# A change to a kernel

A Trainium2 kernel in raw Bass. Each change is traced through the code before it is run; then its result is given, and at the end why.

## The inputs

From the reference program:

~~~python
D_MODEL = 2048
BATCH = 1
SEQ = 256
DEPTH = 2
N_MIXERS = 2
N_ATTN_LAYERS = (DEPTH + 1) // 2
N_SSM_LAYERS = DEPTH // 2
N_HEADS = 16
HEAD_DIM = D_MODEL // N_HEADS
DILATED_GROUPS = ((128, 1), (512, 4), (2048, 16))
N_DGROUPS = len(DILATED_GROUPS)
ATTN_BLOCK = 128
QK_COLS = N_DGROUPS * N_HEADS * HEAD_DIM
V_COLS = N_HEADS * HEAD_DIM
ATTN_IN_COLS = 2 * QK_COLS + V_COLS
SSM_GROUP = 16
SSM_NGROUPS = D_MODEL // SSM_GROUP
SSM_STATE = 64
STEP_MIN = 0.001
STEP_MAX = 0.1
D_FF = 5632
CONV_W = 3
EPS = 1e-6
kernel_name = "hybrid_dilated_attn_s5_convffn_adaln"
~~~

The reference program's inputs, by name, type and shape:

~~~text
x: float32 [1, 256, 2048]
c: float32 [1, 2048]
ada_w: float32 [2, 2048, 12288]
ada_b: float32 [2, 12288]
norm1_g: float32 [2, 2048]
norm2_g: float32 [2, 2048]
attn_w_in: float32 [1, 2048, 14336]
attn_w_out: float32 [1, 2048, 2048]
ssm_w_in: float32 [1, 2048, 2048]
ssm_log_step: float32 [1, 128]
ssm_a_re: float32 [1, 128, 64]
ssm_a_im: float32 [1, 128, 64]
ssm_b_re: float32 [1, 128, 64, 16]
ssm_b_im: float32 [1, 128, 64, 16]
ssm_c_re: float32 [1, 128, 16, 64]
ssm_c_im: float32 [1, 128, 16, 64]
ssm_d: float32 [1, 2048]
ssm_w_gate: float32 [1, 2048, 2048]
ssm_w_out: float32 [1, 2048, 2048]
ffn_w_up: float32 [2, 2048, 11264]
ffn_conv_w: float32 [2, 3, 11264]
ffn_conv_b: float32 [2, 11264]
ffn_w_down: float32 [2, 5632, 2048]
final_norm_g: float32 [2048]
~~~

## The kernel

This version passes the check below. Parts that the changes do not touch are left out, as marked.

~~~python
import math
from contextlib import ExitStack
import numpy as np
import concourse.bass as bass
from concourse import mybir
F32 = mybir.dt.float32
F32R = mybir.dt.float32r
I32 = mybir.dt.int32
ALU = mybir.AluOpType
ACT = mybir.ActivationFunctionType
AX = mybir.AxisListType
P = 128
D = 2048
T = 256
KT = D // P
HEADS = 16
GROUPS = ((128, 1), (512, 4), (2048, 16))
NG = len(GROUPS)
SCALE = P ** -0.5
F = 5632
FB = F // P
HALF = FB // 2
EPS = 1e-6
SG, SC, SP_ = 128, 16, 64
TILES = SG * SP_ // P
NEG = -1e30
PIECE = 8
HI_FIRST, LO_FIRST = 4, 2
# ... lines 29 to 34 stand in the diff
TABS = 8
class Stream:
    def __init__(self, name, base, blocks_before, slots, uses, count, pieces, ring, tight, ada):
        self.base, self.block0, self.count, self.pieces = base, blocks_before, count, pieces
        self.name, self.ring, self.tight, self.slots, self.ada = name, ring, tight, slots, ada
        self.length = len(pieces)
        self.blocks = pieces[-1][0] + 1
        self.uses = list(uses)
        assert self.length % ring == 0 and self.length % LAG == 0 and base % LAG == 0
        assert self.blocks % 2 == 0 and blocks_before % 2 == 0
        self.end_of = [max(j for j, p in enumerate(pieces) if p[0] == b) for b in range(self.blocks)]
    def number(self, i, j):
        return self.base + i * self.length + j
    def block(self, i, b):
        return self.block0 + i * self.blocks + b
    def landed(self, i, j):
        return (i * (self.length // self.ring) + self.uses[j % self.ring] + j // self.ring + 1) * 16
def plan():
    streams, uses, base, blocks = {}, [0] * RAW, 0, 0
    last_ring = RAW
    two = [(0, PIECE, False), (PIECE, PIECE, True)]
    down = [(0, 8, False), (8, 7, False), (15, 7, True)]
    def add(name, count, nblocks, parts, ring=RAW, ada=None):
# ... lines 58 to 72 left out
    add("down0a", 2, 8, down, ada=(1, 5, spread(16, 21)))
    add("up0b", 3, 12, two, ada=(1, 7, spread(16, 21)))
    add("up0b_end", 1, 8, two)
    add("down0b", 2, 8, down, ada=(1, 10, spread(16, 21)))
    add("ssm_in", 4, 4, two, ring=S5_RAW)
    add("gate", 4, 4, two, ring=S5_RAW)
    add("ssm_out", 4, 4, two)
    for h in "ab":
        add("up1" + h, 5, 8, two)
# ... lines 82 to 88 stand in the diff
                step(i, j)
            if not first:
                for f in late.get(j + length, ()):
                    f(i - 1)
            for f in late.get(j, ()):
                f(i)
    body(0, True)
    if count - peel_last > 1:
        with eng.Fori(1, count - peel_last) as i:
# ... lines 98 to 103 stand in the diff
                f(count - 1)
def wait(eng, sem, value):
    if not isinstance(value, int) or value > 0:
        eng.wait_ge(sem, value)
def build(nc, a, out):
    st = plan()
    ctx = ExitStack()
    with ctx:
        def sb(name, shape, dt=F32):
            return ctx.enter_context(nc.sbuf_tensor(name, [P, *shape], dt))
        def bank(name, shape):
# ... lines 115 to 122 stand in the diff
        ada = sb("ada", [ADA, MODW])
        acc = sb("acc", [MODW])
        work = sb("work", [5888])
        ident = sb("ident", [P])
        mean_w = sb("mean_w", [P])
        rstd = sb("rstd", [T])
        meansq, newton = sb("meansq", [T])[:], sb("newton", [T])[:]
        square = sb("square", [T])
        sumsq = sb("sumsq", [T])
        mod = sb("mod", [2, 12 * MODB])
        mod_b = sb("mod_b", [2, 12 * MODB])
# ... lines 134 to 197 left out
        proj = [bank("proj0", [512]), bank("proj1", [512])]
# ... lines 199 to 203 left out
        mod_ps = pmisc[:, 256:256 + MODB]
        norm_ps = pout[:, 0:T]
        bu_ps = [ps1[:, 0:512], ps1[:, 512:1024], pturn, pout]
        y_ps = [ps0, pmisc]
        ef_d = nc.dram_tensor("ef_d", [TILES, P, 96], F32, kind="Internal").ap()
# ... lines 209 to 214 stand in the diff
        hi_ready, lo_ready, piece_done, block_out = sem("hi_ready"), sem("lo_ready"), sem("piece_done"), sem("block_out")
        cs_ready = sem("cs_ready")
        ada_scaled, ada_added, ada_used = sem("ada_scaled"), sem("ada_added"), sem("ada_used")
        mod_summed, mod_ready = sem("mod_summed"), sem("mod_ready")
        prep_link, prep_done = sem("prep_link"), sem("prep_done")
        ef_out, cw_out = sem("ef_out"), sem("cw_out")
        sq_made, sumsq_made, mean_ready = sem("sq_made"), sem("sumsq_made"), sem("mean_ready")
        norm_link, norm_full, norm_hi, norm_lo = sem("norm_link"), sem("norm_full"), sem("norm_hi"), sem("norm_lo")
        scores_done, v_turned, s_biased, max_found, max_ready = (
            sem("scores_done"), sem("v_turned"), sem("s_biased"), sem("max_found"), sem("max_ready"))
        exp_done, v_ready, rden_ready, mix_link, mix_ready = (
            sem("exp_done"), sem("v_ready"), sem("rden_ready"), sem("mix_link"), sem("mix_ready"))
        p_turned, p_copied, pv_done, o_hi, o_lo = (
            sem("p_turned"), sem("p_copied"), sem("pv_done"), sem("o_hi"), sem("o_lo"))
        rel_in = sem("rel_in")
        taps_in = sem("taps_in")
        conv0, conv1, silu_ready, gated_ready, act_hi, act_lo = (
            sem("conv0"), sem("conv1"), sem("silu_ready"), sem("gated_ready"), sem("act_hi"), sem("act_lo"))
        ef_in_s = [sem("ef_in_s0"), sem("ef_in_s1")]
        tab_link, tab_made, y_tile = sem("tab_link"), sem("tab_made"), sem("y_tile")
        tab_out = [sem("tab_out0"), sem("tab_out1")]
        tabs_in = [sem(f"tabs_in{q}") for q in range(TABS)]
        bc_in = [sem("bc_in0"), sem("bc_in1")]
        cc_in = [sem("cc_in0"), sem("cc_in1")]
        c_made = sem("c_made")
        b_made, bu_done, bu_copied, rot_done, zin_added, scanned, xs_done = (
            sem("b_made"), sem("bu_done"), sem("bu_copied"), sem("rot_done"), sem("zin_added"),
            sem("scanned"), sem("xs_done"))
        ypre_done, gelu_done, g_hi, g_lo = (
            sem("ypre_done"), sem("gelu_done"), sem("g_hi"), sem("g_lo"))
        gf_ready, gm_ready, gg_hi, gg_lo = (
            sem("gf_ready"), sem("gm_ready"), sem("gg_hi"), sem("gg_lo"))
        out_ready, out_done = sem("out_ready"), [sem("out_done0"), sem("out_done1")]
# ... lines 248 to 258 left out
        block = ctx.enter_context(nc.Block())
        @block.sync
        def _(sp):
# ... lines 262 to 266 left out
            for n in range(64):
# ... lines 268 to 271 left out
                sp.dma_start(ada[:, n % ADA, :], a["ada_w"][0, m % KT, 2 * (n % 2) + m // KT]).then_inc(
# ... lines 273 to 279 left out
            def weights(name, src):
                s = st[name]
                def load(i, j):
                    blk, k0, nk, _ = s.pieces[j]
                    n = s.number(i, j)
                    ahead = s.tight if isinstance(i, int) else s.ring
                    wait(sp, lo_ready, n - ahead + 1)
                    sp.dma_start(raw[:, j % s.ring, 0:nk * P], src(i, blk)[:, k0 * P:(k0 + nk) * P]).then_inc(
                        raw_in[j % s.ring], 16)
                    if s.ada:
                        layer, part0, when = s.ada
                        for k in when.get(j, ()):
                            if isinstance(n, int) and s.base + j == 0 and k == 0:
                                sp.wait_ge(ada_added, 2 * KT)
                                sp.wait_ge(ada_used, 2 * KT)
                            part = ada_part_done(name) + i
                            sp.wait_ge(ada_used, 32 + KT * (part - 4) + k - ADA + 1)
# ... lines 297 to 299 left out
            def ffn(layer):
                w = a["w_up"][layer]
                d = a["w_down"][layer]
                for half, h in enumerate("ab"):
# ... lines 304 to 307 left out
                    done = u0 + pairs * n.count
# ... lines 309 to 314 left out
            weights("gate", lambda i, b: a["ssm_w_gate"][4 * i + b])
            weights("ssm_out", lambda i, b: a["ssm_w_out"][4 * i + b])
# ... lines 317 to 319 left out
                sp.dma_start(out[:, 4 * q:4 * q + 4, :], hf[:, q % 2]).then_inc(out_done[q % 2], 16)
            for q in range(2):
                sp.wait_ge(out_done[q], 32)
        @block.scalar
# ... lines 324 to 329 stand in the diff
                    act.wait_ge(raw_in[j % s.ring], s.landed(i, j))
                    wait(act, piece_done, s.number(i, j) - LAG + 1)
                    nc.scalar.activation(w_hi[:, j % LAG, 0:nk * P], raw[:, j % s.ring, 0:nk * P],
                                         ACT.Copy).then_inc(hi_ready, 1)
# ... lines 334 to 337 left out
            def root(number):
                act.wait_ge(norm_link, 10 * number + 2)
                nc.scalar.activation(rstd[:], meansq, ACT.Sqrt).then_inc(root_ready, 1)
            def norm(number):
                root(number)
                for q in range(4):
# ... lines 344 to 350 stand in the diff
                if m == 0:
                    act.wait_ge(cs_ready, 1)
                nc.scalar.activation(ada[:, n % ADA, :], ada[:, n % ADA, :], ACT.Copy,
                                     scale=cs[:, m % KT:m % KT + 1]).then_inc(ada_scaled, 1)
            norm(0)
            act.wait_ge(norm_lo, 4)
# ... lines 357 to 363 stand in the diff
                    if m < 6:
                        wait(act, scores_done, head if (hl, m) == (1, 5) else head - 1)
                        dst = qk[:, hl, m, :]
                    else:
                        wait(act, v_turned, head)
                        dst = v_t
                    block_ready(s, i, 7 * hl + m)
                    nc.scalar.activation(dst, proj[(7 * hl + m) % 2][:, 0:T], ACT.Copy).then_inc(block_out, 1)
                return f
            def exponentials(hl):
                def f(i):
                    head = 2 * i + hl
                    act.wait_ge(max_ready, head + 1)
                    nc.scalar.activation(s0, s0, ACT.Exp, bias=small[:, 2:3], scale=SCALE,
                                         accum_out=small[:, 4:5]).then_inc(exp_done, 1)
                    nc.scalar.activation(s1, s1, ACT.Exp, bias=small[:, 3:4], scale=SCALE,
                                         accum_out=small[:, 5:6]).then_inc(exp_done, 1)
                    act.wait_ge(v_turned, head + 1)
                    wait(act, pv_done, head)
                    nc.scalar.activation(v_sb, pmisc[:, 0:2 * P].rearrange("p (a b) -> p a b", a=2),
                                         ACT.Copy).then_inc(v_ready, 1)
                return f
            def copy_p(hl):
                def f(i):
                    head = 2 * i + hl
                    act.wait_ge(p_turned, head + 1)
                    wait(act, pv_done, head)
                    nc.scalar.activation(p_t, pturn[:, 0:3 * P],
                                         ACT.Copy).then_inc(p_copied, 1)
                return f
            def out_high(hl):
                def f(i):
                    head = 2 * i + hl
                    act.wait_ge(pv_done, head + 1)
                    nc.scalar.activation(a_hi[:, head, :], pout[:, 0:T], ACT.Copy).then_inc(o_hi, 1)
                return f
            for hl in range(2):
                for m in range(7):
                    late.setdefault(14 * hl + 2 * m + 5, []).append(evacuate(hl, m))
                late.setdefault(14 * hl + 14 + 9, []).append(exponentials(hl))
                late.setdefault(14 * hl + 14 + 13, []).append(copy_p(hl))
                late.setdefault(14 * hl + 14 + 18, []).append(out_high(hl))
# ... lines 406 to 412 stand in the diff
                        def f(i):
                            t0 = TAB0[name] + i * per + q
                            if isinstance(i, int) and q == 0 and name != "attn_out":
                                act.wait_ge(act_lo, HALF if name == "down0a" else FB)
                            wait(act, tab_link, 2 * t0)
                            act.dma_start(ef_in[:, 0:4], ef_d[bass.ds(t0, 4)].rearrange("t p (a b) -> p t a b", b=16)
                                          ).then_inc(ef_in_s[0], 16)
                        return f
                    def store(q):
                        def f(i):
                            t = TAB0[name] + i * per + q
                            act.wait_ge(tab_made, t + 1)
                            act.dma_start(tab_d[t], tab_o[:, q % 2, :]).then_inc(tab_out[q % 2], 16)
# ... lines 426 to 431 left out
            def up(name, layer):
# ... lines 433 to 435 left out
                def tap2(pl, side):
                    def f(i):
                        pair = pair0 + i * (s.blocks // 2) + pl
                        fb = f0 + i * (s.blocks // 2) + pl
                        block_ready(s, i, 2 * pl + side)
                        wait(act, gated_ready, pair - 1)
                        nc.scalar.activation(conv[:, pl % 2, side, :], proj[side][:, 0:T], ACT.Identity,
                                             bias=tap_b[:, fb, side:side + 1],
                                             scale=taps[:, fb, side, 2:3]).then_inc(conv0, 1)
                        if side == 1:
                            act.wait_ge(block_out, s.block(i, 2 * pl) + 1)
                            nc.scalar.activation(silu[:, pl % 2, :], conv[:, pl % 2, 0, :], ACT.Silu).then_inc(silu_ready, 1)
                    return f
                def act_high(pl):
                    def f(i):
                        pair = pair0 + i * (s.blocks // 2) + pl
                        dst = pair0 % HALF + i * (s.blocks // 2) + pl
# ... lines 453 to 459 stand in the diff
                    late.setdefault(4 * pl + 9, []).append(act_high(pl))
                run_steps(act, s.count, s.length, high(s), late,
                          done=HI_FIRST * (name in ("up0a", "up1a")))
            def load_taps(layer):
                act.dma_start(taps, a["conv_w"][layer]).then_inc(taps_in, 16)
                act.dma_start(tap_b, a["conv_b"][layer]).then_inc(taps_in, 16)
            def ffn(layer):
                act.wait_ge(taps_in, 32 * (layer + 1))
                for h in "ab":
                    up(f"up{layer}{h}", layer)
                    up(f"up{layer}{h}_end", layer)
                    plain(f"down{layer}{h}")
            act.wait_ge(o_lo, HEADS)
# ... lines 473 to 484 left out
            def load_table(t, q):
                wait(act, xs_done, 2 * (t - TABS + 1))
                act.dma_start(tabs[q], tab_d[t].rearrange("p (a b) -> p a b", a=2)).then_inc(tabs_in[q], 16)
            def load_b(n, b):
                wait(act, b_made, n - 1)
                act.dma_start(b_cur[:, b], a["ssm_b"][n]).then_inc(bc_in[b], 16)
            def load_c(n, b):
                wait(act, c_made, n - 1)
                act.dma_start(c_cur[:, b], cw_d[:, bass.ds(n * 4, 4), :].rearrange("p t (a b) -> p t a b", a=2)
                              ).then_inc(cc_in[b], 16)
            for n in range(2):
                load_b(n, n)
                load_c(n, n)
# ... lines 498 to 504 stand in the diff
                    block_ready(s, i, b)
                    if b < 2:
                        wait(act, ypre_done, n - 3)
                    nc.scalar.activation(u[:, b, :], proj[b % 2][:, 0:T], ACT.Copy).then_inc(block_out, 1)
                    if b < 2 or not isinstance(i, int) or i < s.count - 1:
                        load_b(n + 2, b % 2)
                return f
            def take_bu(tl):
                def f(i):
                    t = 16 * i + tl
                    act.wait_ge(bu_done, t + 1)
                    wait(act, rot_done, 2 * (t - 1))
                    if tl == 2:
                        wait(act, g_lo, 4 * i - 1)
                    nc.scalar.activation(bu[:, tl % 2, 0:2, :], bu_ps[tl % 4][:, :].rearrange("p (a b) -> p a b", a=2),
                                         ACT.Copy).then_inc(bu_copied, 1)
                    nc.scalar.activation(bu[:, tl % 2, 2, :], bu_ps[tl % 4][:, 0:T],
                                         ACT.Copy, scale=-1.0).then_inc(bu_copied, 1)
# ... lines 523 to 527 left out
            def gelu(b):
                def f(i):
                    n = 4 * i + b
                    act.wait_ge(ypre_done, n + 1)
                    if b:
                        act.wait_ge(g_lo, n)
                    nc.scalar.activation(geluo[:, b % 2, :], ypre[:, b % 2, :], ACT.Gelu_apprx_tanh).then_inc(gelu_done, 1)
                    act.wait_ge(gelu_done, n + 1)
                    nc.scalar.activation(a_hi[:, n, :], geluo[:, b % 2, :], ACT.Copy).then_inc(g_hi, 1)
                return f
            for b in range(4):
                late.setdefault(2 * b + 5, []).append(take_u(b))
                for q in range(4):
                    late.setdefault(2 * b + 6 + q // 2, []).append(take_bu(4 * b + q))
# ... lines 542 to 548 stand in the diff
                    block_ready(s, i, b)
                    wait(act, gm_ready, n - 1)
                    nc.scalar.activation(sig[:, b % 2, :], proj[b % 2][:, 0:T], ACT.Sigmoid).then_inc(block_out, 1)
                return f
            def gate_high(b):
                def f(i):
                    n = 4 * i + b
                    act.wait_ge(gm_ready, n + 1)
                    nc.scalar.activation(h_hi[:, n, :], gmul[:, b % 2, :], ACT.Copy).then_inc(gg_hi, 1)
# ... lines 558 to 562 left out
            act.wait_ge(gg_lo, KT)
# ... lines 564 to 570 left out
        def _(dve):
            V = nc.vector
            links, adds = [0], [0]
            def link(ins):
                links[0] += 1
                ins.then_inc(prep_link, 1)
# ... lines 577 to 593 left out
            def add_piece(slot, k, done):
# ... lines 595 to 597 left out
                else:
                    dve.wait_ge(ada_used, done)
# ... lines 600 to 611 left out
            def take_mod(layer, part, done):
                dve.wait_ge(mod_summed, done)
                cols = bass.ds(part * MODB, MODB)
                V.tensor_tensor(mod[:, layer, cols], mod_ps, mod_b[:, layer, cols], ALU.add).then_inc(mod_ready, 1)
            def low(s):
                def f(i, j):
                    _, _, nk, _ = s.pieces[j]
                    dve.wait_ge(hi_ready, s.number(i, j) + 1)
                    V.tensor_tensor(w_lo[:, j % LAG, 0:nk * P], raw[:, j % s.ring, 0:nk * P],
                                    w_hi[:, j % LAG, 0:nk * P].bitcast(F32), ALU.subtract).then_inc(lo_ready, 1)
# ... lines 622 to 632 left out
            def take_parts(s, late):
                if s.ada:
                    layer, part0, _ = s.ada
                    before = ada_part_done(s.name)
# ... lines 637 to 639 left out
            R = lambda k: prep[:, k, :]
            lr, li, ls, step, m1, m2, m3, cos, sin, cre, cim, m4, pr, pi = (R(k) for k in range(14))
# ... lines 642 to 718 left out
            def norm(number, mod_layer, shift, after):
# ... lines 720 to 724 left out
                else:
                    V.scalar_tensor_tensor(out=hscale[:], in0=mod[:, mod_layer, shift + KT:shift + 2 * KT], scalar=1.0,
                                           in1=gains[:, number, :], op0=ALU.add, op1=ALU.mult).then_inc(norm_link, 1)
                V.tensor_scalar(meansq, norm_ps, EPS, None, ALU.add).then_inc(norm_link, 1)
                dve.wait_ge(root_ready, number + 1)
# ... lines 730 to 739 left out
                for q in range(4):
                    if q >= 2:
                        if shift is None:
                            dve.wait_ge(out_done[q % 2], 16)
                        else:
                            dve.wait_ge(norm_lo, 4 * number + q - 1)
# ... lines 746 to 759 left out
            def softmax(hl):
                def f(i):
# ... lines 762 to 765 left out
                    wait(dve, p_turned, head)
# ... lines 767 to 778 left out
            def denominators(hl):
                def f(i):
                    head = 2 * i + hl
                    dve.wait_ge(exp_done, 2 * head + 2)
                    wait(dve, mix_ready, 2 * head)
                    V.reciprocal(small[:, 6:8], small[:, 4:6]).then_inc(rden_ready, 1)
                return f
            def out_low(hl):
                def f(i):
                    head = 2 * i + hl
                    dve.wait_ge(o_hi, head + 1)
                    V.tensor_tensor(a_lo[:, head, :], pout[:, 0:T], a_hi[:, head, :].bitcast(F32),
                                    ALU.subtract).then_inc(o_lo, 1)
                return f
            for hl in range(2):
                late.setdefault(14 * hl + 14 + 7, []).append(softmax(hl))
                late.setdefault(14 * hl + 14 + 11, []).append(denominators(hl))
                late.setdefault(14 * hl + 14 + 18, []).append(out_low(hl))
            take_parts(s, late)
            run_steps(dve, s.count, s.length, low(s), late)
            def residual(name, layer, gate):
                s = st[name]
                late = {}
                dve.wait_ge(mod_ready, 12 if layer == 0 else 24)
# ... lines 803 to 809 stand in the diff
                    return f
                for b in range(s.blocks):
                    late.setdefault(s.end_of[b] + 4, []).append(add(b))
                take_parts(s, late)
                run_steps(dve, s.count, s.length, low(s), late)
            def up(name, layer):
# ... lines 816 to 819 left out
                def taps10(pl, side):
                    def f(i):
# ... lines 822 to 832 left out
                        if side == 1:
                            dve.wait_ge(block_out, s.block(i, 2 * pl + 1) + 1)
                            dve.wait_ge(silu_ready, pair + 1)
                            wait(dve, act_lo, pair - 1)
# ... lines 837 to 842 left out
                run_steps(dve, s.count, s.length, low(s), late,
                          done=LO_FIRST * (name in ("up0a", "up1a")))
# ... lines 845 to 858 left out
            def widen_b(b):
                def f(i):
                    n = 4 * i + b
                    dve.wait_ge(bc_in[b % 2], 16 * (2 * i + b // 2 + 1))
                    wait(dve, bu_done, 4 * (n - 1))
                    for g in range(2):
                        ins = V.tensor_scalar(b_wide[:, b % 2, :, g * SP_:(g + 1) * SP_], b_cur[:, b % 2],
                                              halves[:, 2 + g:3 + g], None, ALU.mult)
                    ins.then_inc(b_made, 1)
                return f
            def widen_c(b):
                def f(i):
                    n = 4 * i + b
                    dve.wait_ge(cc_in[b % 2], 16 * (2 * i + b // 2 + 1))
                    wait(dve, y_tile, 4 * (n - 1))
                    for g in range(2):
                        V.tensor_scalar(c_wide[:, b % 2, :, 0:2, g * SC:(g + 1) * SC], c_cur[:, b % 2],
                                        halves[:, g:g + 1], None, ALU.mult)
                        ins = V.tensor_scalar(c_wide[:, b % 2, :, 2, g * SC:(g + 1) * SC], c_cur[:, b % 2, :, 0, :],
                                              halves[:, g:g + 1], -1.0, ALU.mult, ALU.mult)
                    ins.then_inc(c_made, 1)
                return f
            def scan(tl):
                def f(i):
                    t = 16 * i + tl
                    p, q = tl % 2, tl % TABS
                    if tl == 0:
                        wait(dve, gelu_done, 4 * i - 1)
# ... lines 887 to 899 left out
                def f(i):
                    n = 4 * i + b
                    dve.wait_ge(y_tile, 4 * n + 4)
                    if b:
                        wait(dve, gelu_done, n)
                    V.scalar_tensor_tensor(out=ypre[:, b % 2, :], in0=u[:, b, :], scalar=dskip[:, bass.ds(n, 1)],
                                           in1=y_ps[b % 2][:, 0:T], op0=ALU.mult, op1=ALU.add).then_inc(ypre_done, 1)
# ... lines 907 to 916 left out
            def gate(b):
                def f(i):
                    n = 4 * i + b
                    dve.wait_ge(block_out, s.block(i, b) + 1)
                    dve.wait_ge(gf_ready, n + 1)
                    wait(dve, gg_lo, n - 1)
                    V.tensor_tensor(gmul[:, b % 2, :], gfull[:, b % 2, :], sig[:, b % 2, :], ALU.mult).then_inc(gm_ready, 1)
# ... lines 924 to 933 left out
        def _(pool):
# ... lines 935 to 970 left out
                def f(i):
                    head = 2 * i + hl
                    pool.wait_ge(rden_ready, head + 1)
                    for n, v in ((0, s0), (1, s1)):
                        G.tensor_tensor(v[:, 0, :], v[:, 0, :], v[:, 1, :], ALU.add).then_inc(mix_link, 1)
                        pool.wait_ge(mix_link, 4 * head + 2 * n + 1)
                        G.tensor_tensor(v[:, 0, :], v[:, 0, :], v[:, 2, :], ALU.add).then_inc(mix_link, 1)
                        pool.wait_ge(mix_link, 4 * head + 2 * n + 2)
                        G.tensor_tensor(v[:, 0, :], v[:, 0, :], small[:, 6 + n:7 + n].broadcast_to([P, P + n * P]),
                                        ALU.mult).then_inc(mix_ready, 1)
# ... lines 981 to 988 left out
                    def f(i):
                        k = i * s.blocks + b
                        pool.wait_ge(block_out, s.block(i, b) + 1)
                        square_step(k, norm_number)
# ... lines 993 to 1019 left out
            def up(name):
# ... lines 1021 to 1023 left out
                def low_act(pl):
                    def f(i):
                        pair = pair0 + i * (s.blocks // 2) + pl
                        dst = pair0 % HALF + i * (s.blocks // 2) + pl
                        pool.wait_ge(act_hi, pair + 1)
                        G.tensor_tensor(a_lo[:, dst, :], gated[:, pl % 2, :], a_hi[:, dst, :].bitcast(F32),
                                        ALU.subtract).then_inc(act_lo, 1)
# ... lines 1031 to 1045 left out
            def rotate(tl):
                def f(i):
                    t = 16 * i + tl
                    p, q = tl % 2, tl % TABS
                    pool.wait_ge(tabs_in[q], 16 * (16 // TABS * i + tl // TABS + 1))
                    pool.wait_ge(bu_copied, 2 * t + 2)
                    wait(pool, scanned, 2 * (t - 1))
                    G.tensor_tensor(zin[:, p], bu[:, p, 0:2, :], tabs[q][:, 0, :].unsqueeze(1).broadcast_to([P, 2, T]),
                                    ALU.mult).then_inc(rot_done, 1)
                    G.tensor_tensor(zin2[:, p], bu[:, p, 1:3, :], tabs[q][:, 1, :].unsqueeze(1).broadcast_to([P, 2, T]),
                                    ALU.mult).then_inc(rot_done, 1)
                return f
            def g_low(b):
                def f(i):
                    n = 4 * i + b
                    pool.wait_ge(g_hi, n + 1)
                    G.tensor_tensor(a_lo[:, n, :], geluo[:, b % 2, :], a_hi[:, n, :].bitcast(F32),
                                    ALU.subtract).then_inc(g_lo, 1)
# ... lines 1064 to 1071 left out
            def whole(b):
                def f(i):
                    n = 4 * i + b
                    wait(pool, gm_ready, n - 1)
                    G.tensor_tensor(gfull[:, b % 2, :], a_hi[:, n, :].bitcast(F32), a_lo[:, n, :].bitcast(F32),
                                    ALU.add).then_inc(gf_ready, 1)
                return f
            def gate_low(b):
                def f(i):
                    n = 4 * i + b
                    pool.wait_ge(gg_hi, n + 1)
                    G.tensor_tensor(h_lo[:, n, :], gmul[:, b % 2, :], h_hi[:, n, :].bitcast(F32),
                                    ALU.subtract).then_inc(gg_lo, 1)
                return f
            for b in range(4):
                late.setdefault(2 * b + 4, []).append(whole(b))
                late.setdefault(2 * b + 7, []).append(gate_low(b))
            run_steps(pool, s.count, s.length, lambda i, j: None, late)
            residual("ssm_out", 3)
            norm(3)
            ffn(1, 4)
# ... lines 1093 to 1099 stand in the diff
                    if k0 == 0:
                        wait(pe, block_out, s.block(i, b) - 1)
# ... lines 1102 to 1115 stand in the diff
                wait(pe, mod_ready, done)
                for c in range(MODB):
                    ins = mm(mod_ps[:, c:c + 1], v[:, c * P:(c + 1) * P], ones[:, 0:1], start=True, stop=True)
                ins.then_inc(mod_summed, 1)
            def sum_parts(s, late):
                if s.ada:
                    before = ada_part_done(s.name)
                    def f(i):
                        if s.name == "qkv":
                            pe.wait_ge(v_ready, 2 * i + 1)
                        sum_part(acc, before + i, (ada_used, 2 * KT + KT * (before + i - 4) + KT))
                    late.setdefault(s.length - 3, []).append(f)
            def norm(number):
                pe.wait_ge(sumsq_made, KT * (number + 1))
                mm(norm_ps, mean_w[:], sumsq[:], start=True, stop=True).then_inc(mean_ready, 1)
            def h_ready(number):
# ... lines 1132 to 1137 stand in the diff
            sum_part(acc, 3, (ada_used, 2 * KT))
            norm(0)
            s = st["qkv"]
            late = {}
            def scores(hl):
                def f(i):
                    head = 2 * i + hl
                    pe.wait_ge(block_out, 7 * head + 7)
                    wait(pe, s_biased, 2 * head)
                    for g in range(NG):
                        mm(ps0[:, g * P:(g + 1) * P], qk[:, hl, g, 0:P], qk[:, hl, NG + g, 0:P], start=True, stop=True)
                    for g in range(NG):
                        ins = mm(ps1[:, g * T:(g + 1) * T], qk[:, hl, g, P:T], qk[:, hl, NG + g, :], start=True, stop=True)
                    ins.then_inc(scores_done, 1)
                    wait(pe, v_ready, head)
                    pe.wait_ge(mod_ready, 4 + i + hl)
                    for b in range(2):
                        ins = nc.tensor.transpose(pmisc[:, b * P:(b + 1) * P], v_t[:, b * P:(b + 1) * P], ident[:])
                    ins.then_inc(v_turned, 1)
                return f
            def turn(hl):
                def f(i):
                    head = 2 * i + hl
                    pe.wait_ge(mix_ready, 2 * head + 2)
                    wait(pe, p_copied, head)
                    for c, v in enumerate((s0[:, 0, :], s1[:, 0, 0:P], s1[:, 0, P:T])):
                        ins = nc.tensor.transpose(pturn[:, c * P:(c + 1) * P], v, ident[:])
                    ins.then_inc(p_turned, 1)
                return f
            def values(hl):
                def f(i):
                    head = 2 * i + hl
                    pe.wait_ge(p_copied, head + 1)
                    pe.wait_ge(v_ready, head + 1)
                    wait(pe, o_lo, head)
                    mm(pout[:, 0:T], v_sb[:, 0, :], p_t[:, 0:T], start=True, stop=False)
                    mm(pout[:, P:T], v_sb[:, 1, :], p_t[:, T:T + P], start=False, stop=True).then_inc(pv_done, 1)
                return f
            for hl in range(2):
                late.setdefault(14 * hl + 14 + 3, []).append(scores(hl))
# ... lines 1178 to 1196 stand in the diff
            s = st["ssm_in"]
            late = {}
            def b_u(tl):
                def f(i):
                    t = 16 * i + tl
                    b, q = divmod(tl, 4)
                    if q == 0:
                        pe.wait_ge(b_made, 4 * i + b + 1)
                        pe.wait_ge(block_out, s.block(i, b) + 1)
                    wait(pe, bu_copied, 2 * (t - 3))
                    rows = slice(32 * q, 32 * q + 32)
                    for ri in range(2):
                        ins = mm(bu_ps[tl % 4][:, ri * T:(ri + 1) * T], b_wide[rows, b % 2, ri, :], u[rows, b, :],
                                 start=True, stop=True)
                    ins.then_inc(bu_done, 1)
                return f
            def c_x(tl):
                def f(i):
# ... lines 1215 to 1217 left out
                    if q == 0:
                        pe.wait_ge(c_made, n + 1)
                        if b != 1:
                            wait(pe, ypre_done, n - 1)
                    if tl == 2:
                        wait(pe, ypre_done, 4 * i)
                    pe.wait_ge(xs_done, 2 * t + 2)
                    o = y_ps[b % 2][32 * q:32 * q + 32, 0:T]
                    for k, part in enumerate((0, 1, 1, 2)):
                        ins = mm(o, c_wide[:, b % 2, q, part, :], xs[:, tl % 2, k, :], start=(k == 0), stop=(k == 3))
                    ins.then_inc(y_tile, 1)
                return f
            for b in range(4):
                for q in range(4):
# ... lines 1232 to 1240 stand in the diff
_OUT = (P, KT, T)
def kernel(**inputs):
    import concourse.bacc as _bacc
    from concourse.bass_utils import run_bass_kernel_spmd as _run
    v = {k: np.asarray(x) for k, x in inputs.items()}
    cols = lambda m: m.reshape(*m.shape[:-1], -1, P)
    blocks = lambda w: w.reshape(w.shape[0] // P, P, w.shape[1] // P, P).transpose(2, 1, 0, 3)
# ... lines 1248 to 1280 left out
    arrays["rel"] = np.where(seen, -dist, NEG).astype(np.float32)
    slope = 2.0 ** (-8.0 * np.arange(1, HEADS + 1) / HEADS) / SCALE
    arrays["slopes"] = np.tile(slope.astype(np.float32), (P, 1))
    p = np.arange(P)
# ... lines 1285 to 1291 stand in the diff
        aps[name] = nc.dram_tensor("in_" + name, m.shape, F32, kind="ExternalInput").ap()
    aps["ada_w"] = aps["ada_w"].rearrange("l (k p) (h n) -> l k h p n", p=P, n=MODW)
    out = nc.dram_tensor("out", _OUT, F32, kind="ExternalOutput").ap()
    build(nc, aps, out)
    r = _run(nc, [maps], core_ids=[0])
    return r.results[0]["out"].transpose(1, 0, 2).reshape(D, T).T[None]
~~~

## The check

Each version is built for the chip and then run in the instruction-level simulator with its race detector on. The run must end, and the outputs must be finite and agree with the reference within bounds. A version can fail by a data race, a semaphore race, a deadlock, NaN or inf, wrong values, a read of memory that it has not written, or a refusal by the build. The simulator fills memory that was never written with NaN and refuses most reads of bytes that still belong to an earlier tile.

## Change 1, to the kernel above

~~~diff
--- before.py
+++ after.py
@@ -29,6 +29,7 @@
 LAG = 4
 RAW = 8
 S5_RAW = 4
+FOLD_AT = 3
 MODW = 1024
 MODB = MODW // P
 ADA = 4
@@ -82,7 +83,7 @@
         add(f"up1{h}_end", 1, 4, two)
         add("down1" + h, 2, 8, down)
     return streams
-def run_steps(eng, count, length, step, late, peel_last=False, done=0):
+def run_steps(eng, count, length, step, late, peel_last=False, done=0, last=None):
     def body(i, first):
         for j in range(length):
             if not first or j >= done:
@@ -98,6 +99,8 @@
             body(i, False)
     if peel_last:
         body(count - 1, False)
+    if last:
+        last(count - 1)
     for due in sorted(late):
         if due >= length:
             for f in late[due]:
@@ -115,8 +118,11 @@
             return ctx.enter_context(nc.psum_tensor(name, [P, *shape], F32))
         def sem(name):
             return ctx.enter_context(nc.semaphore(name))
-        h_hi, h_lo = sb("h_hi", [KT, T], F32R), sb("h_lo", [KT, T], F32R)
-        a_hi, a_lo = sb("a_hi", [HALF, T], F32R), sb("a_lo", [HALF, T], F32R)
+        h_hl, a_hl = sb("h_hl", [2, KT, T], F32R), sb("a_hl", [2, HALF, T], F32R)
+        h_hi, h_lo = h_hl[:, 0], h_hl[:, 1]
+        a_hi, a_lo = a_hl[:, 0], a_hl[:, 1]
+        tail = sb("tail", [2, T], F32R)
+        ident_r = sb("ident_r", [P], F32R)
         w_hi, w_lo = sb("w_hi", [LAG, PIECE * P], F32R), sb("w_lo", [LAG, PIECE * P], F32R)
         x = sb("x", [KT, T])
         raw = sb("raw", [RAW, PIECE * P])
@@ -209,6 +215,7 @@
         tab_d = nc.dram_tensor("tab_d", [TILES, P, 512], F32, kind="Internal").ap()
         cw_d = nc.dram_tensor("cw_d", [P, TILES, 2 * SC], F32, kind="Internal").ap()
         consts_in, ones_ready = sem("consts_in"), sem("ones_ready")
+        ident_ready, tail_ready, folded = sem("ident_ready"), sem("tail_ready"), sem("folded")
         x_in, root_ready = sem("x_in"), sem("root_ready")
         raw_in = [sem(f"raw_in{s}") for s in range(RAW)]
         ada_in = [sem(f"ada_in{s}") for s in range(ADA)]
@@ -324,6 +331,7 @@
         def _(act):
             act.wait_ge(consts_in, 16 * 10)
             nc.scalar.activation(cs[:], cs[:], ACT.Silu).then_inc(cs_ready, 1)
+            nc.scalar.activation(ident_r[:], ident[:], ACT.Copy).then_inc(ident_ready, 1)
             def high(s):
                 def f(i, j):
                     _, _, nk, _ = s.pieces[j]
@@ -344,7 +352,18 @@
                     act.wait_ge(norm_full, 16 * number + 4 * q + 4)
                     nc.scalar.activation(h_hi[:, 4 * q:4 * q + 4, :], hf[:, q % 2], ACT.Copy).then_inc(norm_hi, 1)
             def block_ready(s, i, b):
-                act.wait_ge(piece_done, s.number(i, s.end_of[b]) + 1)
+                act.wait_ge(folded, s.block(i, b) + 1)
+            def take_tails(s):
+                def take(b):
+                    def f(i):
+                        act.wait_ge(piece_done, s.number(i, s.end_of[b]) + 1)
+                        wait(act, folded, s.block(i, b) - 1)
+                        nc.scalar.activation(tail[:, b % 2, :], proj[b % 2][:, T:2 * T], ACT.Copy).then_inc(tail_ready, 1)
+                    return f
+                late = {}
+                for b in range(s.blocks):
+                    late.setdefault(s.end_of[b] + 3, []).append(take(b))
+                return late
             for m in range(2 * KT):
                 n = 2 * m
                 act.wait_ge(ada_in[n % ADA], 16 * (n // ADA + 1))
@@ -357,7 +376,7 @@
             act.wait_ge(cw_out, 16)
             act.dma_start(rel, a["rel"]).then_inc(rel_in, 16)
             s = st["qkv"]
-            late = {}
+            late = take_tails(s)
             def evacuate(hl, m):
                 def f(i):
                     head = 2 * i + hl
@@ -406,7 +425,7 @@
             run_steps(act, s.count, s.length, high(s), late)
             def plain(name):
                 s = st[name]
-                late = {}
+                late = take_tails(s)
                 if name in TAB0:
                     per = s.length // TAB_EVERY
                     def factors(q):
@@ -453,7 +472,7 @@
                         act.wait_ge(gated_ready, pair + 1)
                         nc.scalar.activation(a_hi[:, dst, :], gated[:, pl % 2, :], ACT.Copy).then_inc(act_hi, 1)
                     return f
-                late = {}
+                late = take_tails(s)
                 for pl in range(s.blocks // 2):
                     late.setdefault(4 * pl + 5, []).append(tap2(pl, 0))
                     late.setdefault(4 * pl + 7, []).append(tap2(pl, 1))
@@ -498,7 +517,7 @@
             for t in range(TABS - 4):
                 load_table(t, t)
             s = st["ssm_in"]
-            late = {}
+            late = take_tails(s)
             def take_u(b):
                 def f(i):
                     n = 4 * i + b
@@ -542,7 +561,7 @@
                 late.setdefault(min(2 * b + 10, 15), []).append(gelu(b))
             run_steps(act, s.count, s.length, high(s), late, peel_last=True, done=HI_FIRST)
             s = st["gate"]
-            late = {}
+            late = take_tails(s)
             def gate(b):
                 def f(i):
                     n = 4 * i + b
@@ -803,7 +822,7 @@
                 def add(b):
                     def f(i):
                         k = i * s.blocks + b
-                        dve.wait_ge(piece_done, s.number(i, s.end_of[b]) + 1)
+                        dve.wait_ge(folded, s.block(i, b) + 1)
                         g = mod[:, layer, bass.ds(gate + k, 1)]
                         V.scalar_tensor_tensor(out=x[:, k, :], in0=proj[b % 2][:, 0:T], scalar=g, in1=x[:, k, :],
                                                op0=ALU.mult, op1=ALU.add).then_inc(block_out, 1)
@@ -1093,7 +1112,7 @@
         @block.tensor
         def _(pe):
             mm = nc.tensor.matmul
-            def products(s, hi, lo, ready):
+            def products(s, hl, ready):
                 def f(i, j):
                     b, k0, nk, last = s.pieces[j]
                     n = s.number(i, j)
@@ -1102,14 +1121,23 @@
                     pe.wait_ge(lo_ready, n + 1)
                     if isinstance(i, int):
                         ready(k0 + nk)
-                    o = proj[b % 2][:, 0:T]
+                    o = proj[b % 2]
                     for k in range(k0, k0 + nk):
                         w = slice((k - k0) * P, (k - k0 + 1) * P)
-                        mm(o, w_hi[:, j % LAG, w], hi[:, k, :], start=(k == 0), stop=False)
-                        mm(o, w_hi[:, j % LAG, w], lo[:, k, :], start=False, stop=False)
-                        ins = mm(o, w_lo[:, j % LAG, w], hi[:, k, :], start=False, stop=last and k == k0 + nk - 1)
+                        mm(o[:, :].rearrange("p (a t) -> p a t", a=2), w_hi[:, j % LAG, w], hl[:, :, k, :],
+                           start=(k == 0), stop=False)
+                        ins = mm(o[:, 0:T], w_lo[:, j % LAG, w], hl[:, 0, k, :], start=False,
+                                 stop=last and k == k0 + nk - 1)
+                        if k == FOLD_AT and (b or not isinstance(i, int) or i):
+                            fold(s, i, b - 1)
                     ins.then_inc(piece_done, 1)
                 return f
+            def fold(s, i, b):
+                pe.wait_ge(tail_ready, s.block(i, b) + 1)
+                mm(proj[b % 2][:, 0:T], ident_r[:], tail[:, b % 2, :], start=False, stop=True,
+                   skip_group_check=True).then_inc(folded, 1)
+            def fold_last(s):
+                return lambda i: fold(s, i, s.blocks - 1)
             def sum_part(v, done, *sources):
                 for sem_, value in sources:
                     pe.wait_ge(sem_, value)
@@ -1132,6 +1160,7 @@
                 return lambda k: pe.wait_ge(norm_lo, 4 * number + -(-k // 4))
             pe.wait_ge(consts_in, 16 * 10)
             pe.wait_ge(ones_ready, 1)
+            pe.wait_ge(ident_ready, 1)
             sum_part(acc2, 0, (ada_added, KT))
             sum_part(acc, 1, (ada_used, KT))
             sum_part(acc2, 2, (ada_added, 2 * KT))
@@ -1178,19 +1207,19 @@
                 late.setdefault(14 * hl + 14 + 11, []).append(turn(hl))
                 late.setdefault(14 * hl + 14 + 13, []).append(values(hl))
             sum_parts(s, late)
-            run_steps(pe, s.count, s.length, products(s, h_hi, h_lo, h_ready(0)), late)
-            def stream(name, hi, lo, ready):
+            run_steps(pe, s.count, s.length, products(s, h_hl, h_ready(0)), late, last=fold_last(s))
+            def stream(name, hl, ready):
                 s = st[name]
                 late = {}
                 sum_parts(s, late)
-                run_steps(pe, s.count, s.length, products(s, hi, lo, ready), late)
+                run_steps(pe, s.count, s.length, products(s, hl, ready), late, last=fold_last(s))
             def ffn(layer, number):
                 for half, h in enumerate("ab"):
-                    stream(f"up{layer}{h}", h_hi, h_lo, h_ready(number))
-                    stream(f"up{layer}{h}_end", h_hi, h_lo, h_ready(number))
+                    stream(f"up{layer}{h}", h_hl, h_ready(number))
+                    stream(f"up{layer}{h}_end", h_hl, h_ready(number))
                     before = FB * layer + HALF * half
-                    stream(f"down{layer}{h}", a_hi, a_lo, lambda k: pe.wait_ge(act_lo, before + k))
-            stream("attn_out", a_hi, a_lo, lambda k: pe.wait_ge(o_lo, k))
+                    stream(f"down{layer}{h}", a_hl, lambda k: pe.wait_ge(act_lo, before + k))
+            stream("attn_out", a_hl, lambda k: pe.wait_ge(o_lo, k))
             norm(1)
             ffn(0, 1)
             norm(2)
@@ -1232,9 +1261,9 @@
                     late.setdefault(2 * b + 4 + q // 2, []).append(b_u(4 * b + q))
                 for q in range(4):
                     late.setdefault(2 * b + 6 + q // 2, []).append(c_x(4 * b + q))
-            run_steps(pe, s.count, s.length, products(s, h_hi, h_lo, h_ready(2)), late)
-            stream("gate", a_hi, a_lo, lambda k: pe.wait_ge(g_lo, k))
-            stream("ssm_out", h_hi, h_lo, lambda k: pe.wait_ge(gg_lo, k))
+            run_steps(pe, s.count, s.length, products(s, h_hl, h_ready(2)), late, last=fold_last(s))
+            stream("gate", a_hl, lambda k: pe.wait_ge(g_lo, k))
+            stream("ssm_out", h_hl, lambda k: pe.wait_ge(gg_lo, k))
             norm(3)
             ffn(1, 3)
             norm(4)
@@ -1285,7 +1314,7 @@
     arrays["halves"] = np.stack([p < SP_, p >= SP_, (p // SC) % 2 == 0, (p // SC) % 2 == 1], 1).astype(np.float32)
     arrays["ident"] = np.eye(P, dtype=np.float32)
     arrays["mean_w"] = np.full((P, P), 1.0 / D, np.float32)
-    nc = _bacc.Bacc("TRN2", target_bir_lowering=False, num_devices=1)
+    nc = _bacc.Bacc("TRN2", target_bir_lowering=False, num_devices=1, dynamic_dma_scratch_size=1024)
     aps, maps = {}, {}
     for name, m in arrays.items():
         maps["in_" + name] = m = np.ascontiguousarray(m)
~~~

### Trace

1. The diff in order.
- `FOLD_AT = 3`; `run_steps` gains `last`, called after all trips and before the flush of items with `due >= length`.
- `h_hl`, `a_hl` replace four buffers, with the old names as views. `tail` [2, T] and `ident_r` [P] are new F32R buffers.
- Three semaphores are new: `ident_ready`, `tail_ready`, `folded`.
- ACT writes `ident_r`. `block_ready` waits on `folded`. `take_tails` copies `proj[b % 2][:, T:2 * T]` into `tail[:, b % 2]`, and every ACT stream starts from it.
- The DVE residual `add` waits on `folded`.
- PE: `products` issues one 512-wide matmul over hi and lo and one 256-wide matmul of `w_lo`. `fold` adds the tail into `proj[..][:, 0:T]`. `fold_last` ends each stream.
- The builder gets `dynamic_dma_scratch_size=1024`.

2. Arithmetic. The wide matmul puts w_hi·hi in columns 0:256 and w_hi·lo in 256:512; the `w_lo` matmul adds w_lo·hi to 0:256. The fold computes ident_r.T @ tail and adds it. All three former products are present once. `tail` is rounded to F32R, but it holds only the small correction, so the rounding is second order.

3. Legality. The output is 2 x 256 fp32 = 2048 B, one bank, and the Trainium skill's limit of 512 output columns per matmul is met exactly. The moving view `hl[:, :, k, :]` has its partitions in dim 0 and two free dims. Both fold operands are F32R. The fold carries `skip_group_check=True`.

4. Is accumulation correct with a late `start=False`? The Trainium skill says a `first_mm` clears the whole bank's bits over the quadrants written, and later writes add where bits are set. Block b's start at k = 0 covers all 512 columns and sets their bits. The fold of b comes during block b+1, whose start is in the other bank. Bank b restarts only at b+2, after the fold, so the fold adds.

5. Does the missing `stop` on columns 256:512 matter? `values` starts on `pout[:, 0:T]`, stops only on `pout[:, P:T]`, and `out_high` reads all of 0:T. That is the same shape of use as a read of columns whose own last matmul had `stop=False`, so the printed code already contains it.

6. Which block does each fold serve? At i = 0, b = 0, `(b or not isinstance(i, int) or i)` is false: no fold. At i = 0, b = 1: `fold(s, 0, 0)` waits `tail_ready >= block0 + 1`. In the loop with b = 0: `block(i, -1)` is the last block of trip i-1; blocks are even, so -1 % 2 = 1 is its slot. A trip with nonzero int i folds too. `fold_last` takes `blocks - 1`. Each first piece has k0 = 0 and at least 7 tiles, so k = 3 is met once per block. Counts follow block numbers.

7. Races on `tail` and the banks. ACT's take waits `piece_done` past the block's final piece and `folded >= block - 1`, so slot b%2 was released by fold b-2. PE reads after `tail_ready`. ACT, with `block_ready`, and the residual on DVE read 0:T only after `folded`. PE restarts a bank after `wait(pe, block_out, s.block(i, b) - 1)`. `piece_done` stays on the last product because `fold` does not assign `ins`. These waits separate the accesses to bank b.

8. Does `taps10` on DVE read the bank before the fold? Its waits stand in lines left out. The printed `tap2` writes `conv` and raises `conv0` after `block_ready`; a DVE wait on `conv0` would inherit the fold. This remains a hidden dependence.

9. Can `fold` deadlock with the simple streams? For two-piece blocks, PE needs take(b) in piece 2b+2; ACT runs it at 2b+4. `high` at 2b+4 waits only for pieces up to 2b, and PE has those. `add(b)` is at 2b+5. For `down`, take is at 3b+5, fold at piece 3b+3, `add` at 3b+6; ACT's `high` at 3b+5 needs pieces through 3b+1. Both progress.

10. `qkv`, length 28. ACT `copy_p(0)` at 27 needs PE `turn(0)` at 25; before that PE folds block 11 at piece 24, served by take(11) at 26. `copy_p(1)` at 41, j = 13, needs `turn(1)` at PE j = 11, behind fold(4) in piece 10, served by take(4) at j = 12. `out_high(1)` at j = 18 needs `values(1)` at PE j = 13, behind fold(5), take(5) at 14. At the end ACT runs take(12) at 28, `evacuate(1, 5)` at 29, take(13) at 30; none needs PE's flush, which starts after `fold_last`. No cycle.

11. `up`. `tap2(pl, 1)` at 4pl+7 needs fold(2pl+1) in piece 4pl+4, which needs block 2pl released through `block_out`. The same step already waits for `block_out` of that block, so DVE must reach it without ACT going further. Closed.

12. `ssm_in`, length 8: takes at 4, 6, 8, 10. In the flush PE has run late items up to 7 and stops in `fold_last` for take(3) at 10. ACT before that runs take(2), `take_bu(4)` to `take_bu(7)` and `take_u(2)`. `b_u(4..7)` run at PE steps 6 and 7, and fold(2) is in piece 6, so they are ahead. `take_bu(7)` needs rotations up to tile 5, which need scans through 3; `c_x(0..3)` are at PE steps 6 and 7. `gelu(0)` at 10 stands after take(3), which is inserted first. In a middle trip, `gelu(3)` of the former trip at j = 7 needs `c_x(15)` at PE j = 5, before fold(2). `take_u(2)`'s `load_b` needs `widen_b(2)`, needing `b_u(0..3)` at PE steps 4 and 5. The due steps of scan and widen are not printed; no printed edge closes a cycle.

13. `sum_parts` at PE step length-3 waits on DVE parts whose steps are unseen. In `down`, `add(6)` at 24 has its fold in piece 21, ahead of the sum. In `up`, the block folded in piece 22 is consumed only at step 25, past the length. Parts within the trip remain reachable.

14. First reads and space. `ident_r` is written by ACT and PE does `pe.wait_ge(ident_ready, 1)`. `tail` is written before `tail_ready`. Growth is 2048 + 512 = 2560 B per partition, while the scratch setting is reduced to 1024. The Trainium skill ties that scratch to software-generated DMA descriptors; the printed DMAs issue from `sp` and `act`. Pool lines are partly hidden.

15. Weighing. The riskiest access is the fold into a bank whose group has ended; `pe.wait_ge(tail_ready, s.block(i, b) + 1)` and the readers' `folded` waits close it. Residual risks are hidden DVE schedules, giving a deadlock, and the reduced scratch or group checks, giving a refusal. No printed line yields a fault, so the forecast is a pass.

Verdict before the run: it passes the check (chance of passing: 76 in 100).

### Result

The version deadlocked.

~~~text
DeadlockException: Deadlock detected!
simulate(): machine quiescent with 25 timeline(s) still parked — deadlock:
  core 0 I-12055: parked on SemWait { wait: SyncWait { sync_type: semaphore, id: 167, ant_name: Some("y_tile"), wait_mode: sem_ge_reg, wait_value: None, wait_reg: Some("DVE_tmp_11995") }, receive_overhead_ns: 7 }
  core 0 I-15159: parked on SemWait { wait: SyncWait { sync_type: semaphore, id: 185, ant_name: Some("bu_copied"), wait_mode: sem_ge_reg, wait_value: None, wait_reg: Some("Pool_tmp_15156") }, receive_overhead_ns: 8 }
  core 0 I-22643: parked on SemWait { wait: SyncWait { sync_type: semaphore, id: 103, ant_name: Some("tail_ready"), wait_mode: sem_ge_reg, wait_value: None, wait_reg: Some("PE_tmp_22640") }, receive_overhead_ns: 29 }
[cut]
~~~

## Trying a fix

PE is parked on `tail_ready`, Pool on `bu_copied`, DVE on `y_tile`; the list is cut. In `ssm_in`, PE's `fold(s, i, 0)` stands in piece 2 and needs `take(0)`, due on ACT at j = 4. In a loop trip ACT first runs `take_bu(12)` and `take_bu(13)`, which are among the former trip's items due at 12. They wait for `bu_done` from `b_u(12)` and `b_u(13)`, due on PE at 10, j = 2, behind the very piece holding that fold. The new fold and `s.end_of[b] + 3` close this ring; Pool and DVE likely wait behind it. A repair must run the take before those items. One step earlier suffices: j = 3 meets former items due at 11, whose `b_u(10)` and `b_u(11)` are at PE 9. The shared `take_tails` line covers every stream.

~~~diff
--- before.py
+++ after.py
@@ -363,5 +363,5 @@
                 late = {}
                 for b in range(s.blocks):
-                    late.setdefault(s.end_of[b] + 3, []).append(take(b))
+                    late.setdefault(s.end_of[b] + 2, []).append(take(b))
                 return late
             for m in range(2 * KT):
~~~

With takes of `ssm_in` at 3, 5, 7 and 9, the former trip's items ahead of them need PE items at most at 9, 11 and 13, all before the folds in pieces 2, 4 and 6. The earlier take waits for `piece_done` sooner, yet the PE items before that piece need only ACT items already run. Semaphore counts and space stay the same. Left-out DVE and Pool schedules may still hide another ring, and a race or refusal may have been masked. Chance of passing: 80 in 100.

The patched version passed the check.

The run confirms that the cycle is gone and bears out the forecast; a chip was not tried. The wait that ACT was parked on is not among the printed entries, so its place in the ring is read from the code. The patch cures the fault and keeps the fold. "A repair must run the take before those items" is too strong: moving the fold behind the carried `b_u` calls would break this cycle too. In every stream ACT now waits for a block's last piece one step sooner, giving up a step of slack.

## Why change 1 failed

The deciding rule stands in `run_steps`: within a step, `late.get(j + length)` runs before `late.get(j)`, and on PE both run after `step(i, j)`, which now holds the fold. Before the change, step 2 of PE held no wait for an ACT copy of a tail. A chip would hang too (not run): the code's waits form the cycle, and the Trainium skill's hang-debugging page lists unsatisfiable semaphore waits as a cause of hangs.

The trace in hindsight. Step 12 went wrong. It checked `take_bu(4)` to `take_bu(7)`, `fold_last`, and `gelu(3)` against fold(2), then concluded "no printed edge closes a cycle". It listed take(0) at 4 but never paired it with fold(0) in a middle trip, and did not visit the carried items due at 12. The printed lines sufficed; the unprinted scan and widen schedules are not needed for this cycle.

Step 15's "No printed line yields a fault" falls with it, and so does its placing of the deadlock risk in "hidden DVE schedules". The scratch size and group checks that it named as risks stand unchanged in the patched version, which passed the check with them.

To carry over. When a new cross-engine wait is put inside a step of a software-pipelined loop, list for every block of a middle trip what both engines still carry from the previous trip. An item carried behind the wait must not feed one that runs ahead of the item that would release the wait, even within the same step.
